# A change to a kernel

A Trainium2 kernel in raw Bass. Each change is traced through the code before it is run; then its result is given, and at the end why.

## The inputs

From the reference program:

~~~python
D_MODEL = 1024
BATCH = 1
SEQ = 256
DEPTH = 2
EPS = 1e-6
N_MEM = 256
MLSTM_HEADS = 4
MLSTM_DH = 128
MLSTM_W = MLSTM_HEADS * MLSTM_DH
MLSTM_CHUNK = 128
CONV_W = 4
M_INIT = -1e30
DIL_PATTERNS = ((128, 1), (512, 4), (2048, 16))
DIL_HEADS_PER_GROUP = 4
DIL_DH = 64
DIL_W = 3 * DIL_HEADS_PER_GROUP * DIL_DH
DIL_OUT_W = DIL_HEADS_PER_GROUP * DIL_DH
Q_BLOCK = 128
MEM_HEADS = 4
MEM_DH = 128
MEM_W = MEM_HEADS * MEM_DH
N_BRANCH = 3
IN_SPLITS = (MLSTM_W, MLSTM_W, MLSTM_W, MLSTM_W, 2 * MLSTM_HEADS, DIL_W, DIL_W, DIL_W, MEM_W, N_BRANCH * D_MODEL)
IN_COLS = 4 * MLSTM_W + 2 * MLSTM_HEADS + 3 * DIL_W + MEM_W + N_BRANCH * D_MODEL
D_FF = 11 * D_MODEL // 4
N_EXPERTS = 8
TOP_K = 2
D_FF_EXPERT = 7 * D_MODEL // 2
MOE_TOKEN_BLOCK = 128
N_DENSE = (DEPTH + 1) // 2
N_MOE = DEPTH // 2
kernel_name = 'hybrid_mlstm_dilated_memory_moe'
_drawn_inputs = setup_inputs
def setup_inputs(seed: int = 0) -> dict:
    key = jax.random.key(seed)
    ks = jax.random.split(key, 24)
    def nrm(k, shape, scale):
        return jax.random.normal(k, shape, jnp.float32) * scale
    def gain(k, shape):
        return 1.0 + 0.02 * jax.random.normal(k, shape, jnp.float32)
    b_i = nrm(ks[4], (DEPTH, MLSTM_HEADS), 0.1)
    b_f = 3.0 + nrm(ks[5], (DEPTH, MLSTM_HEADS), 0.5)
    return {
        'x': nrm(ks[0], (BATCH, SEQ, D_MODEL), 1.0),
        'mem': nrm(ks[1], (BATCH, N_MEM, D_MODEL), 1.0),
        'norm_mix': gain(ks[2], (DEPTH, D_MODEL)),
        'w_in': nrm(ks[3], (DEPTH, D_MODEL, IN_COLS), D_MODEL ** -0.5),
        'conv_qk': nrm(ks[6], (DEPTH, CONV_W, 2 * MLSTM_W), CONV_W ** -0.5),
        'b_gate_if': jnp.concatenate([b_i, b_f], axis=-1),
        'mlstm_norm': gain(ks[7], (DEPTH, MLSTM_W)),
        'norm_mem': gain(ks[8], (DEPTH, D_MODEL)),
        'w_mem_kv': nrm(ks[9], (DEPTH, D_MODEL, 2 * MEM_W), D_MODEL ** -0.5),
        'w_br_m': nrm(ks[10], (DEPTH, MLSTM_W, D_MODEL), MLSTM_W ** -0.5),
        'w_br_d': nrm(ks[11], (DEPTH, DIL_OUT_W, D_MODEL), DIL_OUT_W ** -0.5),
        'w_br_x': nrm(ks[12], (DEPTH, MEM_W, D_MODEL), MEM_W ** -0.5),
        'w_out': nrm(ks[13], (DEPTH, D_MODEL, D_MODEL), D_MODEL ** -0.5),
        'norm_ffn': gain(ks[14], (DEPTH, D_MODEL)),
        'ffn_w_gate': nrm(ks[15], (N_DENSE, D_MODEL, D_FF), D_MODEL ** -0.5),
        'ffn_w_up': nrm(ks[16], (N_DENSE, D_MODEL, D_FF), D_MODEL ** -0.5),
        'ffn_w_down': nrm(ks[17], (N_DENSE, D_FF, D_MODEL), D_FF ** -0.5),
        'moe_router': nrm(ks[18], (N_MOE, D_MODEL, N_EXPERTS), D_MODEL ** -0.5),
        'moe_w_gate': nrm(ks[19], (N_MOE, N_EXPERTS, D_MODEL, D_FF_EXPERT), D_MODEL ** -0.5),
        'moe_w_up': nrm(ks[20], (N_MOE, N_EXPERTS, D_MODEL, D_FF_EXPERT), D_MODEL ** -0.5),
        'moe_w_down': nrm(ks[21], (N_MOE, N_EXPERTS, D_FF_EXPERT, D_MODEL), D_FF_EXPERT ** -0.5),
        'norm_final': gain(ks[22], (D_MODEL,)),
    }
def setup_inputs(seed=0):
    import zlib
    import numpy as np
    out = dict(_drawn_inputs(seed))
    spreads = {}
    factors = {'mlstm_norm': 14.449, 'norm_mem': 8.0, 'norm_final': 7.981, 'norm_ffn': 4.315}
    for name, (base, spread) in spreads.items():
        noise = np.random.default_rng([zlib.crc32(name.encode()), seed]).standard_normal(out[name].shape)
        drawn = base * np.exp(spread * noise) if base else spread * noise
        out[name] = __import__('jax').numpy.asarray(drawn.astype(out[name].dtype))
    for name, factor in factors.items():
        out[name] = (out[name] * factor).astype(out[name].dtype)
    return out
~~~

## The kernel

This version passes the check below. Parts that the changes do not touch are left out, as marked.

~~~python
import concourse.bass as bass
from concourse import mybir
from contextlib import ExitStack
def hybrid_trunk(nc: bass.Bass, x_in, mem_in, norm_mix, w_in, conv_qk, b_gate_if, mlstm_norm, norm_mem,
                 w_mem_kv, w_br_m, w_br_d, w_br_x, w_out, norm_ffn, ffn_w_gate, ffn_w_up, ffn_w_down,
                 moe_router, moe_w_gate, moe_w_up, moe_w_down, norm_final, out):
    f32, f32r, i32 = mybir.dt.float32, mybir.dt.float32r, mybir.dt.int32
    ALU, ACT, AX = mybir.AluOpType, mybir.ActivationFunctionType, mybir.AxisListType
    P = 128
    S, D = x_in.shape[1], x_in.shape[2]
    L = w_in.shape[0]
    TT, KT = S // P, D // P
    NM = mem_in.shape[1]
    MH, MD = 4, 128
    MW = MH * MD
    XH, XD = 4, 128
    XW = XH * XD
    DG, DHG, DD = 3, 4, 64
    DW = DG * DHG * DD
    E = moe_router.shape[2]
# ... lines 21 to 27 stand in the diff
    C_VD = C_QD + 2 * DW
    C_QX = C_VD + DW
    C_G = C_QX + XW
    CH = 2048
    UC = CH // KT
    RAW, HI = 5, 4
    MRAW, MHI = 7, 7
    AHEAD, MAHEAD = 3, 3
    HC = 512
    def rows(w, k0, nk, c0, nc_):
        return w[k0 * P:(k0 + nk) * P, c0:c0 + nc_].rearrange("(t p) n -> p t n", p=P)
    chunks = []
# ... lines 40 to 45 left out
    def mixer_plan(l):
        mem = w_mem_kv[l]
        units = [(i * UC, "F", ("km", i)) for i in range(XW // UC)] + [(XW + i * UC, "T", ("vm", i)) for i in range(XW // UC)]
        for i, (c0, form, to) in enumerate(units):
# ... lines 50 to 56 left out
        def add(kind, c0, width, form):
# ... lines 58 to 86 left out
        for s, (c0, n, form, to) in enumerate(units):
            plan.append(("unit", dict(c=chunk(w, 0, KT, c0, n), form=form, to=to, l=l, ex=extras.pop(s, []), src="x")))
        assert not extras
        for pos, (b, wb, kt) in enumerate(((1, w_br_d[l], DHG * DD // P), (0, w_br_m[l], MW // P), (2, w_br_x[l], XW // P))):
# ... lines 91 to 120 left out
    NJ = FE // HC
# ... lines 122 to 127 left out
    EC = len(moe_chunks)
    assert EC % MRAW == 0 and EC % MHI == 0
    ctx = ExitStack()
    with ctx:
        base = (nc.sbuf_base + 31) // 32 * 32
        top = [base]
        def at(name, shape, dt=f32, off=None):
            size = 4
            for n in shape[1:]:
                size *= n
            if off is None:
                off = top[0]
                top[0] += (size + 31) // 32 * 32
            return nc.alloc_sbuf_tensor_at(name, shape, dt, offset=off)
        raw = [at(f"raw{i}", [P, CH]) for i in range(RAW)]
        lo = [at(f"w_lo{i}", [P, CH], f32r, off=base + i * CH * 4) for i in range(RAW)]
        hi = [at(f"w_hi{i}", [P, CH], f32r) for i in range(HI)]
# ... lines 145 to 149 left out
        xn = at("x_normed", [P, TT, D])
# ... lines 151 to 193 left out
        junk = at("junk", [P, TT, D], off=f0)
        sg = at("silu_g", [P, 2, HC], off=f0)
        hh = at("hidden", [P, 2, HC], off=f0 + 4096)
# ... lines 197 to 200 left out
        yhi = at("y_hi", [P, D], f32r, off=r1 + 8192)
        ylo = at("y_lo", [P, D], f32r, off=r1 + 12288)
# ... lines 203 to 209 left out
        ident = at("ident", [P, P])
        identr = at("ident_r", [P, P], f32r)
        ones = at("ones", [P, P])
# ... lines 213 to 218 left out
        NCW, NROWS = L * 4 * 8, L * 4 * 8 + 3 * L * KT
        cwn = at("channel_rows", [NROWS, P], off=r1 + 2048)
# ... lines 221 to 225 left out
        ss = at("mean_sq_halves", [P, TT, 2])
        var = at("var", [P, TT])
# ... lines 228 to 233 stand in the diff
        ef = at("exp_f", [P, TT, MH])
# ... lines 235 to 253 left out
        lg = at("logits", [P, TT, E])
# ... lines 255 to 271 left out
        gs = at("slot_gate", [P, 1])
        flag = at("overflow", [P, 1], i32)
        assert top[0] <= nc.sbuf_usable_end, (top[0], nc.sbuf_usable_end)
        ps = nc.alloc_psum_tensor("ps", [P, 8, HC], f32)
# ... lines 276 to 279 left out
        hi_done, lo_done, chunk_used = sem("hi_done"), sem("lo_done"), sem("chunk_used")
        ident_made, bif_loaded = sem("ident_made"), sem("gate_bias_loaded")
        consts_loaded, consts_made, masks_made = sem("consts_loaded"), sem("consts_made"), sem("masks_made")
        cw_psum, cw_ready = sem("conv_w_psum"), sem("conv_w_ready")
# ... lines 284 to 286 left out
        rstd_ready, normed = sem("rstd_diag_ready"), sem("normed")
        tr_psum, tr_hi, tr_lo = sem("transposed"), sem("transposed_hi"), sem("transposed_lo")
        unit_done, unit_act, unit_dve = sem("unit_done"), sem("unit_read_act"), sem("unit_read_dve")
# ... lines 290 to 306 left out
        m_pick, m_gath, m_xehi, m_xelo, m_putp, m_put, m_y, m_scat, m_added = (sem("moe_" + n) for n in ("pick", "gathered", "xe_hi", "xe_lo", "put_psum", "put", "y", "scattered", "added"))
        squares, m_squares = sem("mean_squares"), sem("moe_mean_squares")
        xn_hi, xn_lo = sem("x_normed_hi"), sem("x_normed_lo")
        m_gsp = sem("moe_slot_gate_parts")
        m_yhi, m_gs = sem("moe_y_hi"), sem("moe_slot_gate")
        out_stored = sem("out_stored")
        gunits = []
        for kind, a in plan:
# ... lines 315 to 326 left out
        for kind, a in plan:
# ... lines 328 to 342 left out
        for kind, a in plan:
# ... lines 344 to 354 left out
        def view(t, n, kt):
            return t[:, 0:n * kt].rearrange("p (k n) -> p k n", k=kt)
        new, n_rstd, seen = {}, {}, 0
        for kind, a in plan:
# ... lines 359 to 361 left out
            elif kind == "xt":
                new[a["src"]] = a["tr"]
# ... lines 364 to 369 stand in the diff
        HT_ORDER = [4, 2, 3, 0, 1]
# ... lines 371 to 380 left out
        def evac(l, kind, i=None):
# ... lines 382 to 393 left out
        def _(eng):
# ... lines 395 to 408 left out
            def experts(r):
                with eng.Fori(0, E) as e:
                    for k, (kind, j, part) in enumerate(moe_chunks):
                        eng.wait_ge(chunk_used, e * EC + (NDC + r * E * EC + k - MRAW + 1))
                        w = {"g": moe_w_gate, "u": moe_w_up, "d": moe_w_down}[kind][0][bass.ds(e, 1)]
                        if kind == "d":
                            k0 = 4 * j + 2 * part
                            src = w[:, k0 * P:(k0 + 2) * P, 0:D]
                            dst = view(raw_moe[k % MRAW], D, 2)
                        else:
                            src = w[:, 4 * part * P:4 * (part + 1) * P, j * HC:(j + 1) * HC]
                            dst = view(raw_moe[k % MRAW], HC, 4)
                        eng.dma_start(dst, src.rearrange("e (t p) n -> p (e t) n", p=P))\
                           .then_inc(moe_loaded[k % MRAW], 16)
            experts(0)
            eng.wait_ge(flag_ready, 1)
# ... lines 425 to 434 stand in the diff
            def link(ins):
                n[0] += 1
                ins.then_inc(pool_seq, 1)
                eng.wait_ge(pool_seq, n[0])
# ... lines 439 to 474 left out
            eng.wait_ge(tr_psum, tr_ht[L - 1][4] + 1)
# ... lines 476 to 482 stand in the diff
                eng.tensor_tensor(xnlo[:, t, :], xn[:, t, :], xnhi[:, t, :].bitcast(f32), ALU.subtract).then_inc(xn_lo, 1)
# ... lines 484 to 486 left out
        def _(eng):
            n = [0]
            def link(ins):
                n[0] += 1
                ins.then_inc(act_seq, 1)
                eng.wait_ge(act_seq, n[0])
            def act(dst, src, func=ACT.Copy, **kw):
                return eng.activation(dst, src, func, **kw)
            def split_hi(c):
# ... lines 496 to 498 left out
                kt, n_ = chunks[c][1:]
# ... lines 500 to 505 stand in the diff
                eng.wait_ge(chunk_used, e * EC + (NDC + r * E * EC + m - MHI + 1))
                act(hi_moe[m % MHI][:, :], raw_moe[m % MRAW][:, :]).then_inc(hi_done, 1)
            def mean_square(scratch, t, h):
                cols = slice(h * HC, (h + 1) * HC)
                return act(scratch[:, t, cols], x[:, t, cols], ACT.Square, scale=D ** -0.5, accum_out=ss[:, t, h:h + 1])
            def transposed_hi(tr, bank, dst):
                eng.wait_ge(tr_psum, tr + 1)
                act(dst, ps[:, bank, :]).then_inc(tr_hi, 1)
            def xt(a):
                dst = mthi if a["src"] == "mem" else xthi
# ... lines 516 to 522 left out
            def unit(a):
                (kind, i), l, u = a["to"], a["l"], a["u"]
                eng.wait_ge(*product[u])
                src = ps[:, u % 2, :]
                fm2 = src.rearrange("p (f s) -> p f s", f=2)
                cols = slice(i * UC, (i + 1) * UC)
                if kind in ("km", "qx", "qd", "kd"):
                    dst = {"km": kmT, "qx": qx, "qd": qd, "kd": kd}[kind]
                    act(dst[:, 2 * i:2 * i + 2, :], fm2).then_inc(unit_act, 1)
                elif kind in ("vm", "vd"):
                    act({"vm": vm, "vd": vd}[kind][:, :, cols], fm2).then_inc(unit_act, 1)
                elif kind == "vml":
                    act(vaug[:, :, 2 * i:2 * i + 2, 0:MD],
                        src.rearrange("p (t h d) -> p t h d", t=TT, h=2)).then_inc(unit_act, 1)
                elif kind in ("qm", "km2"):
# ... lines 538 to 540 left out
                    act(convx[:, ci % 2, :, 3:3 + S], fm2).then_inc(unit_act, 1)
                elif kind == "om":
                    act(so[:, :, cols], fm2, ACT.Tanh, scale=0.5).then_inc(unit_act, 1)
                elif kind == "g":
# ... lines 545 to 552 stand in the diff
                    act(ef[:, :, :], ef[:, :, :], ACT.Ln, bias=1.0).then_inc(if_ln, 1)
                if kind == "route":
# ... lines 555 to 561 stand in the diff
            def extra(name, k, l, a):
                pt = slots_mem * l + k + (XH if name[0] == "d" else 0)
                mix = mixes * l + k + {"m": 0, "d": XH + MH}.get(name[0], 0)
# ... lines 565 to 629 left out
            def hidden_hi(r, e, j):
                eng.wait_ge(m_tp, e * NJ + (r * E * NJ + j + 1))
                act(hThi[:, j % 2, :], ps[:, 4 + j % 2, :]).then_inc(m_thi, 1)
# ... lines 633 to 636 left out
            def experts(r):
                for m in range(0 if r else AHEAD, MAHEAD):
                    split_hi_moe(r, 0, m)
                gathered_hi(r, 0)
                with eng.Fori(0, E) as e:
                    act(warm[:, :], ident[:, 0:1], ACT.Silu)
                    for k, (kind, j, part) in enumerate(moe_chunks):
                        if kind == "g" and part == 1:
                            eng.wait_ge(chunk_used, e * EC + (NDC + r * E * EC + k + 1))
                            if j >= 2:
                                eng.wait_ge(m_hid, e * NJ + (r * E * NJ + j - 1))
                            act(sg[:, j % 2, :], ps[:, 2 * (j % 2), :], ACT.Silu).then_inc(m_silu, 1)
                            if j:
                                hidden_hi(r, e, j - 1)
# ... lines 651 to 658 stand in the diff
                            split_hi_moe(r, e, k + MAHEAD)
                        else:
                            with eng.If(e < E - 1):
# ... lines 662 to 674 stand in the diff
        def _(eng):
            CNT=[0]
            def cm(f,*a,**k):
                r_=f(*a,**k)
                CNT[0]=r_.ins.name
                return r_
            def mm3(dst, a, b, first, last):
                cm(eng.matmul, dst, a[0], b[0], start=first, stop=False)
                cm(eng.matmul, dst, a[0], b[1], start=False, stop=False)
                return cm(eng.matmul, dst, a[1], b[0], start=False, stop=last)
            def mm(dst, pairs):
                for i, (a, b) in enumerate(pairs):
                    last = cm(eng.matmul, dst, a, b, start=i == 0, stop=i == len(pairs) - 1)
                return last
            def parts(pair, *index):
                return tuple(t[index] for t in pair)
            XT = (xthi, xtlo)
            def weights(c):
                kt, n_ = chunks[c][1:]
                return view(hi[c % HI], n_, kt), view(lo[c % RAW], n_, kt)
            def transposes(bank, src, ks):
                for i, k in enumerate(ks):
                    for t in range(TT):
                        last = cm(eng.transpose, ps[:, bank, (i * TT + t) * P:(i * TT + t + 1) * P],
                                             src[:, t, k * P:(k + 1) * P], ident[:, :])
                last.then_inc(tr_psum, 1)
            def xt_part(a, first, k):
                if first and k % 2 == 0 and a.get("fresh") is not None:
                    eng.wait_ge(tr_lo, a["fresh"] + k // 2 + 1)
            def unit(a):
                c, u, l = a["c"], a["u"], a["l"]
                kt, n_ = chunks[c][1:]
                w = weights(c)
                wait_bank(eng, u)
                xT = (mthi, mtlo) if a["src"] == "mem" else XT
                if a["form"] == "F":
                    for f in range(n_ // P):
                        for k in range(kt):
# ... lines 713 to 718 stand in the diff
                            xt_part(a, t == 0, k)
                            last = mm3(ps[:, u % 2, t * n_:(t + 1) * n_], parts(xT, slice(None), k, slice(t * P, (t + 1) * P)),
                                       parts(w, slice(None), k), k == 0, k == kt - 1)
                last.then_inc(chunk_used, 1)
                for name, k in a["ex"]:
                    extra(name, k, l, a)
            def extra(name, k, l, a):
                print('STEP',CNT[0],'ex',name,k)
                pt = slots_mem * l + k + (XH if name[0] == "d" else 0)
                mix = mixes * l + k + {"m": XH if name[:2] == "ml" else 0, "d": XH + MH}.get(name[0], 0)
                if name == "memA":
                    eng.wait_ge(unit_act, evac(l, "qx"))
                    if k >= 2:
                        eng.wait_ge(p_mem, XH * l + k - 1)
                    for t in range(TT):
                        last = mm(ps[:, 2 + k % 2, t * NM:(t + 1) * NM], [(qx[:, k, t * P:(t + 1) * P], kmT[:, k, :])])
                    last.then_inc(s_mem, 1)
                elif name == "memC":
                    eng.wait_ge(p_mem, XH * l + k + 1)
                    if pt:
                        eng.wait_ge(pt_ready, pt)
                    pv = probs[:, k % 2, 0:2, :].rearrange("p a b -> p (a b)")
                    for i in range(4):
                        last = cm(eng.transpose, ps[:, 5, i * P:(i + 1) * P], pv[:, i * P:(i + 1) * P], ident[:, :])
                    last.then_inc(pt_psum, 1)
                elif name == "memE":
                    eng.wait_ge(pt_ready, pt + 1)
                    if mix:
# ... lines 747 to 757 left out
                elif name in ("brow", "mrow"):
                    n_ = 2 * l + (name == "mrow")
# ... lines 760 to 780 left out
                elif name in ("dS", "dR"):
# ... lines 782 to 789 left out
                    for g in ((0, 1) if name == "dS" else (2,)):
                        q_, k_ = qd[o:o + DD, 2 * g + tile, :], kd[o:o + DD, 2 * g + tile, :]
                        mm(ps[:, 2 + g % 2, 0:P], [(q_[:, 0:P], k_[:, 0:P])])
                        mm(ps[:, 2 + g % 2, P:3 * P], [(q_[:, P:S], k_)]).then_inc(s_d, 1)
                elif name == "dT":
                    eng.wait_ge(p_d, DHG * l + k + 1)
                    eng.wait_ge(pt_ready, pt)
                    if not k:
                        eng.wait_ge(rows_read, 2 * l + 2)
                    for b in range(3):
                        for g in range(DG):
                            last = cm(eng.transpose, ps[:, 5 + b, g * P:(g + 1) * P],
                                                 probs[:, k % 2, g, b * P:(b + 1) * P], ident[:, :])
                    last.then_inc(pt_psum, 1)
                elif name == "dE":
                    eng.wait_ge(pt_ready, pt + 1)
# ... lines 806 to 811 left out
                elif name == "ht":
                    src, ks, _, _ = ht_src(k)
# ... lines 814 to 820 left out
                        eng.wait_ge(mix_read, mixes * (l + 1))
                    if HT_ORDER.index(k) >= 2:
                        eng.wait_ge(tr_lo, a["tr"][k] - 1)
                    transposes(ht_bank(k), src, ks)
            def keep_warm(n_):
                for _ in range(n_):
                    cm(eng.matmul, ps[:, 3, 0:P], ones[:, :], ones[:, :], start=True, stop=True)
            def normed_transposes(a):
                src, rd = (mem, rdm) if a["src"] == "mem" else (x, rdx)
                if a["n"] % 3 == 2:
                    keep_warm(16)
                eng.wait_ge(rstd_ready, a["rstd"])
                if a["src"] == "mem":
# ... lines 834 to 841 left out
                    eng.wait_ge(y_read, 4)
                for q in range(KT // 2):
                    for i in range(2):
                        for t in range(TT):
                            last = cm(eng.matmul, ps[:, 4 + q, (i * TT + t) * P:(i * TT + t + 1) * P],
                                              src[:, t, (2 * q + i) * P:(2 * q + i + 1) * P], rd[:, t, :],
                                              start=True, stop=True)
                    last.then_inc(tr_psum, 1)
            eng.wait_ge(ident_made, 1)
            keep_warm(8)
            eng.wait_ge(consts_loaded, 64)
            cm(eng.transpose, ps[:, 3, 0:NROWS], cwn[:, :], ident[0:NROWS, 0:NROWS]).then_inc(cw_psum, 1)
            for kind, a in plan:
                print('STEP',CNT[0],kind,a.get('to',''),a.get('ex',''))
                l = a.get("l")
                if kind == "xt":
                    normed_transposes(a)
                elif kind == "merged":
# ... lines 860 to 866 left out
                eng.wait_ge(lo_done, c + 1)
# ... lines 868 to 921 left out
            mm(ps[:, 7, 2 * E:3 * E], [(ones[:, :], sel[:, 0, :]), (ones[:, :], sel[:, 1, :])]).then_inc(route_pos, 1)
            def gather(r, e, first=False):
# ... lines 924 to 926 left out
                if first:
                    eng.wait_ge(xn_lo, TT)
                for k in range(KT):
                    last = mm(ps[:, 2 + k // 4, (k % 4) * P:(k % 4 + 1) * P],
# ... lines 931 to 940 stand in the diff
                        .then_inc(m_scat, 1)
            def hidden_T(r, e, j):
                eng.wait_ge(m_hid, e * NJ + (r * E * NJ + j + 1))
                for i in range(4):
                    last = cm(eng.transpose, ps[:, 4 + j % 2, i * P:(i + 1) * P], hh[:, j % 2, i * P:(i + 1) * P], ident[:, :])
# ... lines 946 to 958 stand in the diff
            def expert_chunk(r, e, k):
                kind, j, part = moe_chunks[k]
                eng.wait_ge(lo_done, e * EC + (NDC + r * E * EC + k + 1))
                if kind == "d":
                    w = view(hi_moe[k % MHI], D, 2), view(lo_moe[k % MRAW], D, 2)
                    if part == 0:
                        eng.wait_ge(m_tlo, e * NJ + (r * E * NJ + j + 1))
# ... lines 966 to 985 left out
                elif kind == "g":
# ... lines 987 to 991 left out
                    else:
                        eng.wait_ge(m_tlo, e * NJ + (r * E * NJ + j - 2))
                    hidden_T(r, e, j - 1)
                elif j == 1:
                    eng.wait_ge(m_added, e * 4 + (r * (E + 1) * 4 + 4))
# ... lines 997 to 1005 stand in the diff
        def _(eng):
            n = [0]
            def link(ins):
                n[0] += 1
                ins.then_inc(dve_seq, 1)
                eng.wait_ge(dve_seq, n[0])
            tt, ts, stt = eng.tensor_tensor, eng.tensor_scalar, eng.scalar_tensor_tensor
            def split_lo(c):
                if c >= NDC:
                    split_lo_moe(0, 0, c - NDC)
# ... lines 1016 to 1021 stand in the diff
                eng.wait_ge(hi_done, e * EC + (NDC + r * E * EC + m + 1))
                tt(lo_moe[m % MRAW][:, :], raw_moe[m % MRAW][:, :], hi_moe[m % MHI][:, :].bitcast(f32), ALU.subtract)\
                    .then_inc(lo_done, 1)
            def transposed_lo(tr, bank, dst, hi_):
                eng.wait_ge(tr_hi, tr + 1)
                tt(dst, ps[:, bank, :], hi_.bitcast(f32), ALU.subtract).then_inc(tr_lo, 1)
# ... lines 1028 to 1034 left out
            def mean_square(src, t, h):
                cols = slice(h * HC, (h + 1) * HC)
                return eng.tensor_tensor_reduce(xn[:, t, cols], src[:, t, cols], src[:, t, cols], 1.0 / D, 0.0,
                                                ALU.mult, ALU.add, ss[:, t, h:h + 1])
# ... lines 1039 to 1041 left out
            def stats(n_):
                src, rd = (mem, rdm) if n_ == 0 else (x, rdx)
# ... lines 1044 to 1058 left out
            def xt(a):
                hi_, lo_ = (mthi, mtlo) if a["src"] == "mem" else (xthi, xtlo)
                for q in range(KT // 2):
                    eng.wait_ge(tr_hi, a["tr"] + q + 1)
                    for i in range(2):
                        k = 2 * q + i
                        last = stt(lo_[:, k, :], ps[:, 4 + q, i * S:(i + 1) * S], gain_col(a["n"], k), hi_[:, k, :].bitcast(f32),
                                   ALU.mult, ALU.subtract)
                    last.then_inc(tr_lo, 1)
# ... lines 1068 to 1074 stand in the diff
                    for f in range(2):
                        y = convy[:, ci % 2, f * S:(f + 1) * S]
                        xx = convx[:, ci % 2, f, j:j + S]
# ... lines 1078 to 1090 left out
            def unit(a):
                (kind, i), l, u = a["to"], a["l"], a["u"]
                cols = slice(i * UC, (i + 1) * UC)
                if kind == "om":
                    eng.wait_ge(unit_act, read_count(u))
                    link(ts(so[:, :, cols], so[:, :, cols], 0.5, 0.5, ALU.mult, ALU.add))
                elif kind == "g":
                    eng.wait_ge(unit_act, read_count(u))
                    v = gates[:, i // 4, :, (i % 4) * UC:(i % 4 + 1) * UC]
                    ts(v, v, 0.5, 0.5, ALU.mult, ALU.add).then_inc(gate_done, 1)
                elif kind == "if":
                    eng.wait_ge(unit_act, read_count(u))
# ... lines 1103 to 1108 stand in the diff
                    eng.wait_ge(if_ln, l + 1)
                    stt(lf[:, :, :], f_, 0.0, ef[:, :, :], ALU.min, ALU.subtract).then_inc(logf, 1)
                elif kind == "route":
                    route(u)
                for name, k in a["ex"]:
                    extra(name, k, l, a)
            def extra(name, k, l, a):
# ... lines 1116 to 1122 left out
                elif name in ("memE", "dE"):
                    eng.wait_ge(mix_psum, mix + 1)
                    link(eng.reciprocal(rec[:, :], den[:, k % 2, :]))
                    dst, w_ = (hx, XD) if name == "memE" else (hd, DD)
# ... lines 1127 to 1190 left out
                elif name in ("dS", "dR"):
                    eng.wait_ge(consts_made, 2)
                    for g in ((0, 1) if name == "dS" else (2,)):
                        eng.wait_ge(s_d, DG * (DHG * l + k) + g + 1)
                        tt(probs[:, k % 2, g, :], ps[:, 2 + g % 2, 0:3 * P], dmask[:, g, :], ALU.add).then_inc(d_masked, 1)
                    if name == "dR":
# ... lines 1197 to 1199 left out
                        ts(nb[:, k % 2, :], mx[:, k % 2, :], -(DD ** -0.5), None, ALU.mult).then_inc(max_d, 1)
                elif name == "ht":
                    _, _, dst, k0 = ht_src(k)
# ... lines 1203 to 1208 stand in the diff
                    own = lg[:, t, :].unsqueeze(2).broadcast_to([P, E, E])
                    tt(gt[:, :, :], others, own, ALU.is_gt)
                    link(tt(eq[:, :, :], others, own, ALU.is_equal))
                    link(tt(eq[:, :, :], eq[:, :, :], lt[:, :, :], ALU.mult))
                    link(tt(gt[:, :, :], gt[:, :, :], eq[:, :, :], ALU.add))
# ... lines 1214 to 1231 left out
            for kind, a in plan:
# ... lines 1233 to 1283 left out
                elif kind == "outproj" and a["q"] == 1:
                    for t in range(TT):
                        u = a["u"] + t
                        eng.wait_ge(*product[u])
                        cols = slice(a["h"] * HC, (a["h"] + 1) * HC)
# ... lines 1289 to 1298 left out
                elif kind == "ffn_end":
                    eng.wait_ge(chunk_used, chunk_of["down", NP_ - 1] + 1)
                    for t in range(TT):
                        for h in range(2):
                            cols = slice(h * HC, (h + 1) * HC)
# ... lines 1304 to 1312 left out
            def gathered_lo(r, e):
                eng.wait_ge(m_xehi, e + (r * E + 1))
                tt(xelo[:, :, :].rearrange("p k s -> p (k s)"), ps[:, 2:4, :].rearrange("p a b -> p (a b)"),
                   xehi[:, :, :].rearrange("p k s -> p (k s)").bitcast(f32), ALU.subtract).then_inc(m_xelo, 1)
            def hidden_lo(r, e, j):
                eng.wait_ge(m_thi, e * NJ + (r * E * NJ + j + 1))
# ... lines 1319 to 1331 stand in the diff
                    split_lo_moe(r, 0, m)
                gathered_lo(r, 0)
                with eng.Fori(0, E) as e:
                    for k, (kind, j, part) in enumerate(moe_chunks):
                        if kind == "g" and part == 1:
                            if j == 0:
                                scattered(r, e)
                            else:
                                hidden_lo(r, e, j - 1)
                            if j == 3:
                                with eng.If(e < E - 1):
                                    picks(r, e + 1)
                        if kind == "u" and part == 1:
                            eng.wait_ge(chunk_used, e * EC + (NDC + r * E * EC + k + 1))
                            eng.wait_ge(m_silu, e * NJ + (r * E * NJ + j + 1))
                            tt(hh[:, j % 2, :], ps[:, 2 * (j % 2) + 1, :], sg[:, j % 2, :], ALU.mult).then_inc(m_hid, 1)
                        if kind == "d" and part == 0 and j == 0:
                            eng.wait_ge(m_putp, e + (r * E + 1))
# ... lines 1350 to 1357 stand in the diff
                            split_lo_moe(r, e, k + MAHEAD)
# ... lines 1359 to 1372 stand in the diff
            normed_rows(1, gain_f)
# ... lines 1374 to 1392 left out
~~~

## The check

Each version is built for the chip and then run in the instruction-level simulator with its race detector on. The run must end, and the outputs must be finite and agree with the reference within bounds. A version can fail by a data race, a semaphore race, a deadlock, NaN or inf, wrong values, a read of memory that it has not written, or a refusal by the build. The simulator fills memory that was never written with NaN and refuses most reads of bytes that still belong to an earlier tile.

## Change 1, to the kernel above

~~~diff
--- before.py
+++ after.py
@@ -21,7 +21,7 @@
     FF = ffn_w_gate.shape[2]
     FE = moe_w_gate.shape[3]
     EPS, NEG = 1e-6, -1e30
-    assert TT == 2 and NM == S and MD == P and XD == P and E == 8
+    assert TT == 2 and NM == S and MD == P and XD == P and E == 2 * MH == 8
     C_QM, C_KM, C_VM, C_OM = 0, MW, 2 * MW, 3 * MW
     C_IF = 4 * MW
     C_QD = C_IF + 2 * MH
@@ -228,6 +228,7 @@
         nt = at("newton", [P, TT])
         nti = at("half_bits", [P, TT], i32)
         rstd = at("rstd", [P, TT])
+        two = at("narrow_products", [P, TT, 2 * E])
         ifr = at("if_raw", [P, TT, 2 * MH])
         ifb = at("if_pre", [P, TT, 2 * MH])
         nab = at("neg_abs_f", [P, TT, MH])
@@ -364,6 +365,9 @@
                 a["rstd"] = n_rstd[0 if a["src"] == "mem" else a["n"]]
             elif kind in ("unit", "gate"):
                 a["fresh"] = new.pop(a.get("src", "x"), None)
+        def narrow(c):
+            kt, n_ = chunks[c][1:]
+            return hi[c % HI][:, 0:2 * kt * n_].rearrange("p (k b n) -> p k b n", k=kt, b=2)
         def gain_col(n, k):
             i = NCW + (n % 3 * L + n // 3) * KT + k
             return cw[:, i:i + 1]
@@ -425,10 +429,11 @@
             over = eng.value_load(flag[0:1, 0:1], min_val=0, max_val=1)
             with eng.If(over > 0):
                 experts(1)
-            for t in range(TT):
-                eng.wait_ge(normed, TT + t + 1)
-                eng.dma_start(out[0, t * P:(t + 1) * P, :], xn[:, t, :]).then_inc(out_stored, 16)
-            eng.wait_ge(out_stored, 16 * TT)
+            for i in range(2 * TT):
+                t, cols = i // 2, slice(i % 2 * HC, (i % 2 + 1) * HC)
+                eng.wait_ge(normed, 2 * TT + i + 1)
+                eng.dma_start(out[0, t * P:(t + 1) * P, cols], xn[:, t, cols]).then_inc(out_stored, 16)
+            eng.wait_ge(out_stored, 16 * 2 * TT)
         @block.gpsimd
         def _(eng):
             n = [0]
@@ -476,7 +481,7 @@
             eng.dma_start(gain[:, :], norm_ffn[L - 1].partition_broadcast(P)).then_inc(gain_loaded, 16)
             eng.wait_ge(merged_ready, 4 * L)
             eng.memset(yhi[:, :].bitcast(f32), 0.0)
-            eng.memset(ylo[:, :].bitcast(f32), 0.0).then_inc(m_y, 1)
+            eng.memset(ylo[:, :].bitcast(f32), 0.0).then_inc(m_y, 2)
             eng.memset(put[:, :, :].bitcast(f32), 0.0).then_inc(m_put, 1)
             for t in range(TT):
                 eng.wait_ge(xn_hi, t + 1)
@@ -500,6 +505,9 @@
                 eng.wait_ge(raw_loaded[c % RAW], 16 * (c // RAW + 1))
                 if c >= HI:
                     eng.wait_ge(chunk_used, c - HI + 1)
+                if n_ <= 2 * MH:
+                    act(narrow(c)[:, :, 0, :], view(raw[c % RAW], n_, kt)).then_inc(hi_done, 1)
+                    return
                 act(hi[c % HI][:, 0:kt * n_], raw[c % RAW][:, 0:kt * n_]).then_inc(hi_done, 1)
             def split_hi_moe(r, e, m):
                 eng.wait_ge(moe_loaded[m % MRAW], e * (16 * EC // MRAW) + 16 * (m // MRAW + 1 + r * E * EC // MRAW))
@@ -545,8 +553,7 @@
                     b, q = i // 4, i % 4
                     act(gates[:, b, :, q * UC:(q + 1) * UC], fm2, ACT.Tanh, scale=0.5).then_inc(unit_act, 1)
                 else:
-                    w, dst = (2 * MH, ifr) if kind == "if" else (E, lg)
-                    act(dst[:, :, :], src[:, 0:TT * w].rearrange("p (t n) -> p t n", t=TT)).then_inc(unit_act, 1)
+                    act(two[:, :, :], src[:, 0:2 * TT * E].rearrange("p (t n) -> p t n", t=TT)).then_inc(unit_act, 1)
                 if kind == "if":
                     eng.wait_ge(if_neg, l + 1)
                     link(act(ef[:, :, :], nab[:, :, :], ACT.Exp))
@@ -555,7 +562,7 @@
                     eng.wait_ge(route_sel, 1)
                     act(eg[:, :, :], eg[:, :, :], ACT.Exp).then_inc(route_exp, 1)
                     for t in range(TT):
-                        eng.wait_ge(normed, t + 1)
+                        eng.wait_ge(normed, 2 * (t + 1))
                         act(xnhi[:, t, :], xn[:, t, :]).then_inc(xn_hi, 1)
                 for name, k in a["ex"]:
                     extra(name, k, l, a)
@@ -651,8 +658,9 @@
                         if kind == "u" and part == 1 and j == 1:
                             eng.wait_ge(m_putp, e + (r * E + 1))
                             act(put[:, :, :].rearrange("p t s -> p (t s)"), ps[:, 5, 0:TT * P]).then_inc(m_put, 1)
+                        if k == EC - 4:
+                            hidden_hi(r, e, NJ - 1)
                         if k == EC - 3:
-                            hidden_hi(r, e, NJ - 1)
                             with eng.If(e < E - 1):
                                 gathered_hi(r, e + 1)
                         if k + MAHEAD < EC:
@@ -662,13 +670,14 @@
                                 split_hi_moe(r, e, k + MAHEAD)
                     eng.wait_ge(chunk_used, e * EC + (NDC + (r * E + 1) * EC))
                     eng.wait_ge(m_gs, e + (r * E + 1))
-                    act(yhi[:, :], ps[:, 6:8, :].rearrange("p a b -> p (a b)"), scale=gs[:, 0:1]).then_inc(m_yhi, 1)
+                    for h in range(2):
+                        act(yhi[:, h * HC:(h + 1) * HC], ps[:, 6 + h, :], scale=gs[:, 0:1]).then_inc(m_yhi, 1)
                 for i in range(4):
                     eng.wait_ge(m_added, (r + 1) * (E + 1) * 4 - 3 + i)
-                    mean_square(junk, i // 2, i % 2).then_inc(m_squares, 1)
-            experts(0)
+                    mean_square(junk, i % 2, i // 2).then_inc(m_squares, 1)
             eng.wait_ge(flag_ready, 1)
             over = eng.value_load(flag[0:1, 0:1], min_val=0, max_val=1)
+            experts(0)
             with eng.If(over > 0):
                 experts(1)
         @block.tensor
@@ -713,6 +722,19 @@
                             xt_part(a, f == 0, k)
                             last = mm3(ps[:, u % 2, f * S:(f + 1) * S], parts(w, slice(None), k, slice(f * P, (f + 1) * P)),
                                        parts(xT, slice(None), k), k == 0, k == kt - 1)
+                elif n_ <= 2 * MH:
+                    w2 = narrow(c)
+                    for t in range(TT):
+                        o = t * 2 * n_
+                        for k in range(kt):
+                            xt_part(a, t == 0, k)
+                            xk = parts(xT, slice(None), k, slice(t * P, (t + 1) * P))
+                            both = w2[:, k, :, :].rearrange("p b n -> p (b n)")
+                            if k == 0:
+                                cm(eng.matmul, ps[:, u % 2, o:o + 2 * n_], xk[0], both, start=True, stop=False)
+                            last = cm(eng.matmul, ps[:, u % 2, o:o + n_], xk[1], w2[:, k, 0, :], start=False, stop=False)
+                            if k:
+                                last = cm(eng.matmul, ps[:, u % 2, o:o + 2 * n_], xk[0], both, start=False, stop=k == kt - 1)
                 else:
                     for t in range(TT):
                         for k in range(kt):
@@ -931,10 +953,11 @@
                               [(v[:, t, k * P:(k + 1) * P], pick[:, t, :]) for t in range(TT) for v in (xnhi, xnlo)])
                 last.then_inc(m_gath, 1)
             def scatter(r, e):
-                eng.wait_ge(m_y, e + (r * (E + 1) + 1))
                 eng.wait_ge(m_put, e + (r * (E + 1) + 1))
                 for i in range(4):
-                    t, h = i // 2, i % 2
+                    h, t = i // 2, i % 2
+                    if t == 0:
+                        eng.wait_ge(m_y, e * 2 + (r * (E + 1) * 2 + h + 1))
                     if i >= 2:
                         eng.wait_ge(m_added, e * 4 + (r * (E + 1) * 4 + i - 1))
                     mm(ps[:, 4 + i % 2, :], [(put[:, t, :], v[:, h * HC:(h + 1) * HC]) for v in (yhi, ylo)])\
@@ -946,13 +969,15 @@
                 last.then_inc(m_tp, 1)
             def experts_all(r):
                 gather(r, 0, first=True)
+                keep_warm(10)
                 with eng.Fori(0, E) as e:
                     eng.wait_ge(m_xelo, e + (r * E + 1))
                     for k in range(EC):
                         expert_chunk(r, e, k)
-                        if k == EC - 3:
+                        if k == EC - 4:
                             eng.wait_ge(m_tlo, e * NJ + (r * E * NJ + NJ - 2))
                             hidden_T(r, e, NJ - 1)
+                        if k == EC - 3:
                             with eng.If(e < E - 1):
                                 gather(r, e + 1)
                 scatter(r, E)
@@ -997,9 +1022,9 @@
                     for t in range(TT):
                         mm(ps[:, 5, t * P:(t + 1) * P], [(pick[:, t, :], identr[:, :])])
                     mm(ps[:, 5, TT * P:TT * P + 2], [(pick[:, t, :], curg[:, t, :]) for t in range(TT)]).then_inc(m_putp, 1)
-            experts_all(0)
             eng.wait_ge(flag_ready, 1)
             over = eng.value_load(flag[0:1, 0:1], min_val=0, max_val=1)
+            experts_all(0)
             with eng.If(over > 0):
                 experts_all(1)
         @block.vector
@@ -1016,6 +1041,10 @@
                     return
                 kt, n_ = chunks[c][1:]
                 eng.wait_ge(hi_done, c + 1)
+                if n_ <= 2 * MH:
+                    tt(narrow(c)[:, :, 1, :], view(raw[c % RAW], n_, kt), narrow(c)[:, :, 0, :].bitcast(f32),
+                       ALU.subtract).then_inc(lo_done, 1)
+                    return
                 tt(lo[c % RAW][:, 0:kt * n_], raw[c % RAW][:, 0:kt * n_], hi[c % HI][:, 0:kt * n_].bitcast(f32),
                    ALU.subtract).then_inc(lo_done, 1)
             def split_lo_moe(r, e, m):
@@ -1068,7 +1097,9 @@
             def normed_rows(i, gain_):
                 eng.wait_ge(gain_loaded, 16 * (i + 1))
                 for t in range(TT):
-                    stt(xn[:, t, :], x[:, t, :], rstd[:, t:t + 1], gain_[:, :], ALU.mult, ALU.mult).then_inc(normed, 1)
+                    for cols in (slice(0, HC), slice(HC, D)):
+                        stt(xn[:, t, cols], x[:, t, cols], rstd[:, t:t + 1], gain_[:, cols], ALU.mult, ALU.mult)\
+                            .then_inc(normed, 1)
             def conv(l, ci, u):
                 eng.wait_ge(unit_act, read_count(u))
                 for j in (3, 2, 1, 0):
@@ -1103,6 +1134,7 @@
                     link(eng.memset(convx[:, :, :, 0:3], 0.0))
                     if l == 0:
                         eng.wait_ge(bif_loaded, 16)
+                    link(tt(ifr[:, :, :], two[:, :, 0:E], two[:, :, E:2 * E], ALU.add))
                     link(tt(ifb[:, :, :], ifr[:, :, :], bif[:, l:l + 1, :].broadcast_to([P, TT, 2 * MH]), ALU.add))
                     f_ = ifb[:, :, MH:2 * MH]
                     stt(nab[:, :, :], f_, -1.0, f_, ALU.mult, ALU.min).then_inc(if_neg, 1)
@@ -1203,6 +1235,7 @@
                     transposed_lo(a["tr"][k], ht_bank(k), *(dst[i][:, k0:k0 + 2, :].rearrange("p k s -> p (k s)") for i in (1, 0)))
             def route(u):
                 eng.wait_ge(unit_act, read_count(u))
+                link(tt(lg[:, :, :], two[:, :, 0:E], two[:, :, E:2 * E], ALU.add))
                 for t in range(TT):
                     link(eng.tensor_reduce(m1[:, t:t + 1], lg[:, t, :], AX.X, ALU.max))
                     others = lg[:, t, :].unsqueeze(1).broadcast_to([P, E, E])
@@ -1319,13 +1352,13 @@
                 tt(hTlo[:, j % 2, :], ps[:, 4 + j % 2, :], hThi[:, j % 2, :].bitcast(f32), ALU.subtract).then_inc(m_tlo, 1)
             def scattered(r, e):
                 for i in range(4):
-                    t, h = i // 2, i % 2
+                    h, t = i // 2, i % 2
                     eng.wait_ge(m_scat, e * 4 + (r * (E + 1) * 4 + i + 1))
                     cols = slice(h * HC, (h + 1) * HC)
                     tt(x[:, t, cols], ps[:, 4 + i % 2, :], x[:, t, cols], ALU.add).then_inc(m_added, 1)
             def experts(r):
                 if r:
-                    eng.memset(ylo[:, :].bitcast(f32), 0.0).then_inc(m_y, 1)
+                    eng.memset(ylo[:, :].bitcast(f32), 0.0).then_inc(m_y, 2)
                     eng.memset(put[:, :, :].bitcast(f32), 0.0).then_inc(m_put, 1)
                 picks(r, 0)
                 for m in range(0 if r else AHEAD, MAHEAD):
@@ -1350,8 +1383,9 @@
                             eng.tensor_copy(gs2[:, :], ps[:, 5, TT * P:TT * P + 2]).then_inc(m_gsp, 1)
                             eng.wait_ge(m_gsp, e + (r * E + 1))
                             tt(gs[:, :], gs2[:, 0:1], gs2[:, 1:2], ALU.add).then_inc(m_gs, 1)
+                        if k == EC - 4:
+                            hidden_lo(r, e, NJ - 1)
                         if k == EC - 3:
-                            hidden_lo(r, e, NJ - 1)
                             with eng.If(e < E - 1):
                                 gathered_lo(r, e + 1)
                         if k + MAHEAD < EC:
@@ -1359,14 +1393,16 @@
                         else:
                             with eng.If(e < E - 1):
                                 split_lo_moe(r, e, k + MAHEAD)
-                    eng.wait_ge(m_yhi, e + (r * E + 1))
-                    stt(ylo[:, :], ps[:, 6:8, :].rearrange("p a b -> p (a b)"), gs[:, 0:1], yhi[:, :].bitcast(f32),
-                        ALU.mult, ALU.subtract).then_inc(m_y, 1)
+                    for h in range(2):
+                        cols = slice(h * HC, (h + 1) * HC)
+                        eng.wait_ge(m_yhi, e * 2 + (r * E * 2 + h + 1))
+                        stt(ylo[:, cols], ps[:, 6 + h, :], gs[:, 0:1], yhi[:, cols].bitcast(f32),
+                            ALU.mult, ALU.subtract).then_inc(m_y, 1)
                 scattered(r, E)
                 eng.wait_ge(m_squares, 4 * (r + 1))
-            experts(0)
             eng.wait_ge(flag_ready, 1)
             over = eng.value_load(flag[0:1, 0:1], min_val=0, max_val=1)
+            experts(0)
             with eng.If(over > 0):
                 experts(1)
             row_scale()
~~~

### Trace

1. The hunks, in order.
 - The assert also requires `2 * MH == 8`.
 - A new SBUF tile `two` is [P, 2, 16], 128 bytes per partition.
 - `narrow(c)` is a new view of `hi[c % HI]`.
 - SP stores `out` in four column halves and waits on `normed` and `out_stored`.
 - Pool increments `m_y` by 2 with the `ylo` memset.
 - ACT `split_hi` gets a narrow branch. The "if" and "route" units evacuate 32 columns to `two`. The `normed` waits become 2 and 4.
 - `hidden_hi(NJ-1)` moves to `EC - 4`. `yhi` is written in halves with two `m_yhi` increments. The `mean_square` order swaps. `experts(0)` moves behind `flag_ready`.
 - PE gets a narrow matmul branch. `scatter` goes half first with `m_y` per half. `keep_warm(10)` follows the first gather (bank 3). `hidden_T` moves to `EC - 4`, and `experts_all(0)` moves behind the flag.
 - DVE gets a narrow `split_lo`, split `normed_rows`, sums from `two`, a new scattered order, `hidden_lo` at `EC - 4`, `ylo` in halves, and `experts(0)` behind the flag.

2. Narrow weights. With kt = 8 and n_ = 8, `hi[c % HI][:, 0:128]` is viewed as [P, 8, 2, 8], inside the 2048 columns. ACT writes plane 0 and increments `hi_done`. DVE waits `hi_done, c + 1`, writes plane 1 and increments `lo_done`, for which PE waits `c + 1`. Can a later hi write overtake the matmuls? `eng.wait_ge(chunk_used, c - HI + 1)` stands before the new branch, so the slot is protected.

3. Narrow accumulation. For t = 0 the output is columns 0:16, for t = 1 columns 16:32. At k = 0, `xk[0]` times `both` starts the group over all 16 columns, then `xk[1]` times hi adds into the first 8. For k = 1 to 7 both matmuls add, and `stop` falls at k = 7 on the wide one. The start at t = 1 clears the written bits of the bank. The Trainium skill's PSUM page says that clearing touches bits and not data, and t = 0 is already complete, so nothing is lost. Columns 0:8 hold hi·hi + lo·hi and 8:16 hold hi·lo; DVE adds them. That is the same three-product sum as `mm3`.

4. `two` has one ACT writer per narrow unit. DVE reads it after `unit_act, read_count(u)`. Could the second layer's write overtake the first layer's read? ACT waits `if_neg, l + 1`, which follows the DVE add through `link`, before going on. `ifr` and `lg` are now written by DVE itself, with `link` before their readers.

5. `normed`. `normed_rows(0)` gives 1 to 4, and ACT waits 2 for t = 0 and 4 for t = 1. `normed_rows(1)` gives 5 to 8, and SP waits 5, 6, 7, 8 for (t, half) = (0,0), (0,1), (1,0), (1,1), the order in which DVE writes. The closing wait is 64, from four stores of 16. These counts agree.

6. `m_y` and `m_yhi`. The memset makes `m_y` 2; `scatter(0,0)` waits 1 and 2. Expert 0 raises it to 3 and 4; `scatter(0,1)` waits 3 and 4. A middle expert, e = 4, waits 9 and 10. `scatter(0,8)` waits 17 and 18, and 2 + 16 = 18. In round 1 the memset gives 20, and the waits start at 19. `m_yhi` for e = 7 is waited at 15 and 16, with 16 increments made. DVE reads bank 6 while ACT may read bank 7, which are different banks. Banks 6 and 7 are only released to PE after both halves, since `scatter` waits both. An increment of 2 on a compute instruction departs from the skill's plain statement of 1. No printed refusal follows from it, so some doubt remains there.

7. Scatter order. i = 0..3 gives (h, t) = (0,0), (0,1), (1,0), (1,1) on PE and DVE alike, in banks 4, 5, 4, 5. At i = 2, `m_added` at 1 frees bank 4. `mean_square(junk, i % 2, i // 2)` waits 33 to 36 and touches the half just added.

8. The `EC - 4` move. NJ = 3584 / 512 = 7, so j = 6 uses bank 4. `hidden_T` waits `m_hid` 7, made by DVE at the u chunk of j = 6. The chunk list is not printed in full; 42 chunks follow from 7 times 6. On ACT and DVE the moved call stands before the split of chunk EC-1. Of the splits, PE at EC-4 needs only the one made at EC-7, so no cycle shows. `m_tlo >= 5` frees bank 4 from j = 4.

9. `experts` behind the flag. All of ACT, PE and DVE now wait `flag_ready` first. The setter is in left-out lines, so nothing more can be said of it.

10. `keep_warm(10)` after `gather(r, 0, first=True)`. Which bank does it write? `cm(eng.matmul, ps[:, 3, 0:P], ones[:, :], ones[:, :], start=True, stop=True)`, that is bank 3, columns 0:128. The gather writes `ps[:, 2 + k // 4, (k % 4) * P:(k % 4 + 1) * P]` for k = 0..7: k = 4 lands in bank 3, columns 0:128, and k = 5 to 7 fill the rest of bank 3. `last.then_inc(m_gath, 1)` is on k = 7, before the ten new matmuls.

11. Who still needs bank 3? DVE `gathered_lo` reads `ps[:, 2:4, :]` after `m_xehi`, and that semaphore comes from ACT's `gathered_hi`, which follows the gather. Is there a wait between the gather and the warm matmuls? In `experts_all` the first wait after them is `eng.wait_ge(m_xelo, e + (r * E + 1))`, inside the loop, behind `keep_warm`; `keep_warm` itself contains none. So PE writes bank 3, columns 0:128, while DVE's read of those bytes is unordered with it, and ACT's extraction of the gather is in the same position.

12. Consequence. PE issues the ten matmuls directly behind the gather, while the readers wake on `m_gath` and then `m_xehi`. This is an unordered write against reads, and also the same bank and quadrant on two engines, which the skill's PSUM page names a collision. If the writes land first, the k = 4 block of expert 0's tokens becomes 128.0, so values would be wrong as well. The missing order exists on every schedule and is seen at that access, before any output is compared.

13. Weighing. The counts in steps 2 to 8 agree. The `m_y` increment of 2 and the unseen flag setter are minor doubts. The warm matmuls over the gathered bank are certain to be unordered with ACT and DVE. The forecast is a data race on PSUM bank 3 at the first expert, ahead of the wrong values it could also cause.

Verdict before the run: it fails with a data race (chance of passing: 3 in 100).

### Result

The version failed with a data race.

~~~text
PsumBankConflict: PSUM bank conflict (core 0): Activation READ(ps) and the earlier PE WRITE(ps) both use PSUM bank 3, partitions 0-31, and nothing orders them: the earlier instruction is PE instruction #5818 and engine Activation is only synchronized with PE instructions through #5808.
Prior Instruction I-8974 :  PE Matmult out=[dt.float32@ps_set+1536:[[4096, 128], [1, 128]]] in=[dt.float32@ones_124_set:[[128, 128], [1, 128]], dt.float32@ones_124_set:[[128, 128], [1, 128]]] start_tensor_calc=True stop_tensor_calc=True tile_size=(128, 128) tile_position=(0, 0) 
Current Instruction I-1974 : ACT Activation wait:S[moe_gathered]>=1 out=[dt.float32r@xe_hi_111_set:[[1024, 128], [1, 1024]]] in=[dt.float32@ps_set+1024:[[4096, 128], [1, 1024]], 0, 1, 0] func=ActivationFunctionType.Copy  update:S[moe_xe_hi]++1
~~~

## Trying a fix

Steps 10 to 12 found this. PE #5808 ends the gather; #5818 is the tenth matmul of `keep_warm(10)`, in bank 3, which Activation reads after `moe_gathered`. The warm matmuls need a drained bank; bank 0 is one, and expert 0's first gate chunk overwrites it.

~~~diff
--- before.py
+++ after.py
@@ -845,7 +845,7 @@
                         eng.wait_ge(tr_lo, a["tr"][k] - 1)
                     transposes(ht_bank(k), src, ks)
-            def keep_warm(n_):
+            def keep_warm(n_, bank=3):
                 for _ in range(n_):
-                    cm(eng.matmul, ps[:, 3, 0:P], ones[:, :], ones[:, :], start=True, stop=True)
+                    cm(eng.matmul, ps[:, bank, 0:P], ones[:, :], ones[:, :], start=True, stop=True)
             def normed_transposes(a):
                 src, rd = (mem, rdm) if a["src"] == "mem" else (x, rdx)
@@ -970,5 +970,5 @@
             def experts_all(r):
                 gather(r, 0, first=True)
-                keep_warm(10)
+                keep_warm(10, bank=0)
                 with eng.Fori(0, E) as e:
                     eng.wait_ge(m_xelo, e + (r * E + 1))
~~~

In round 0 `xn_lo` follows ACT's read of the router unit and DVE's earlier reads; in round 1 the last `m_hid` follows both readers of banks 0 and 1. Bank 0 is therefore free, and its next writer is PE itself. No count changes. The remaining risks are an unseen use of bank 0 before the gather and a later fault that the race hid, such as the moved `EC - 4` calls. Chance of passing: 87 in 100.

The patched version passed the check.

The run bears out the cause: with the ten matmuls in bank 0, no further fault showed; it was not run on a chip. The patch cures the fault, adds no wait and keeps the warm matmuls. That the first gate chunk overwrites bank 0, and that lines 868 to 921 leave it drained, rest on left-out lines. No printed place needs the same mend. Whether the run entered round 1 is not shown, and no hunk was tested alone.

## Why change 1 failed

The rule that decides the case is the PSUM page's: two engines may not touch one bank in the same partitions at once, and an increment covers the matmul that carries it and those before it, since matmuls finish in program order, but nothing issued after it.

Before the change, PE's next step after the first gather was the wait on `m_xelo`, which follows ACT's and DVE's reads of the gathered banks.

A chip would be harmed (not run): gathered columns can be overwritten before they are read, and the PSUM page gives overlapping access as `PSUM_COLLISION`. The wrong values that the trace also expected share this cause.

The trace in hindsight. Steps 10 and 11 decided it and hold: the first placed the warm write on the gather's k = 4 block, the second found no wait in between. The counts of steps 6 and 7 hold on a recount: `m_y` ends round 0 at 18 and the waits of `scatter` end at 18, and `mean_square` waits 33 to 36.

Step 8's 42 chunks rest on a left-out list, step 9 on the left-out setter of `flag_ready`, and step 12's 128.0 on the left-out fill of `ones`. The doubts of steps 6 and 9 are settled for the check: the patched version keeps the `m_y` increments of 2, the experts behind the flag and the `EC - 4` move, and it passed.

To carry over. When matmuls, dummy or not, are added behind a producer whose semaphore is already attached, check which PSUM bank they write and whether an engine released by that semaphore, directly or through another, may still be using that bank.
